# Second-layer MLP up-projection: joining the two token halves into one wide moving operand, and placing the out-projection's scratch inside the joined activation tile

A Trainium2 kernel in Tile, reviewed for correctness before it was run.

## The reference

~~~python
import jax, jax.numpy as jnp
from jax import lax
import numpy as np
D_MODEL = 1024
BATCH = 1
SEQ = 1024
DEPTH = 2
GRID_W = 64
CTX_LEN = 256
N_MIXERS = 2
D_FF = 4 * D_MODEL
CONV_W = 3
ML_HEADS = 8
ML_DV = D_MODEL // ML_HEADS
ML_DQK = ML_DV // 2
ML_QK_COLS = 2 * ML_HEADS * ML_DQK
ML_QKV_COLS = ML_QK_COLS + ML_HEADS * ML_DV
ML_PROJ_COLS = ML_QKV_COLS + ML_HEADS * ML_DV
ML_CHUNK = 128
EPS = 1e-6
N_CONV_LAYERS = (DEPTH + N_MIXERS - 1) // N_MIXERS
N_MLSTM_LAYERS = DEPTH // N_MIXERS
kernel_name = 'hybrid_shortconv_mlstm_dit'
def _rmsnorm(x, w):
    x32 = x.astype(jnp.float32)
    y = x32 * lax.rsqrt(jnp.mean(x32 * x32, axis=-1, keepdims=True) + EPS)
    return y.astype(x.dtype) * w
def _modulate(h, shift, scale):
    return h * (1 + scale) + shift
def _dwconv_centred(u, w, axis):
    n = u.shape[axis]
    half = CONV_W // 2
    pad = [(0, 0)] * u.ndim
    pad[axis] = (half, CONV_W - 1 - half)
    up = jnp.pad(u, pad)
    out = w[0] * lax.slice_in_dim(up, 0, n, axis=axis)
    for j in range(1, CONV_W):
        out = out + w[j] * lax.slice_in_dim(up, j, j + n, axis=axis)
    return out
def _short_conv_mixer(h, w_in, conv_w, w_out, rows):
    bsz, t_len, d = h.shape
    b_gate, c_gate, u = jnp.split(h @ w_in, 3, axis=-1)
    u = c_gate * u
    if rows is None:
        y = _dwconv_centred(u, conv_w, axis=1)
    else:
        y = _dwconv_centred(u.reshape(bsz, rows, GRID_W, d), conv_w, axis=2).reshape(bsz, t_len, d)
    return (b_gate * y) @ w_out
def _sqrelu_mlp(h, w1, w2):
    return jnp.square(jax.nn.relu(h @ w1)) @ w2
def _mlstm_inputs(h, w_qkvo, w_if, b_if, with_o):
    bsz, t_len, _ = h.shape
    p = h @ (w_qkvo if with_o else w_qkvo[:, :ML_QKV_COLS])
    q = p[..., :ML_HEADS * ML_DQK]
    k = p[..., ML_HEADS * ML_DQK:ML_QK_COLS]
    v = p[..., ML_QK_COLS:ML_QKV_COLS]
    o = p[..., ML_QKV_COLS:] if with_o else None
    def heads(a, dh):
        return a.reshape(bsz, t_len, ML_HEADS, dh).transpose(0, 2, 1, 3).astype(jnp.float32)
    q = heads(q, ML_DQK) * (ML_DQK ** -0.5)
    k = heads(k, ML_DQK)
    v = heads(v, ML_DV)
    g = (jnp.einsum('btd,rdg->rbgt', h, w_if) + b_if[:, None, :, None]).astype(jnp.float32)
    ig = g[:, :, :ML_HEADS]
    lf = jax.nn.log_sigmoid(g[:, :, ML_HEADS:])
    return q, k, v, o, ig, lf
def _mlstm_scan(q, k, v, ig, lf, state, with_output):
    bsz, nh, t_len, _ = q.shape
    dv = v.shape[-1]
    nc = t_len // ML_CHUNK
    def chunks(a):
        a = a.reshape(a.shape[:2] + (nc, ML_CHUNK) + a.shape[3:])
        return jnp.moveaxis(a, 2, 0)
    xs = (chunks(q), chunks(k), chunks(v), chunks(ig), chunks(lf))
    tri = jnp.tril(jnp.ones((ML_CHUNK, ML_CHUNK), dtype=bool))
    def body(carry, inp):
        c_mat, n_vec, m = carry
        qc, kc, vc, ic, fc = inp
        b = jnp.cumsum(fc, axis=-1)
        out = None
        if with_output:
            logd = b[..., :, None] - b[..., None, :] + ic[..., None, :]
            logd = jnp.where(tri, logd, -jnp.inf)
            inter = b + m[..., None]
            m_t = jnp.maximum(inter, jnp.max(logd, axis=-1))
            s = jnp.einsum('bhtd,bhsd->bhts', qc, kc) * jnp.exp(logd - m_t[..., None])
            w_inter = jnp.exp(inter - m_t)
            num = jnp.einsum('bhts,bhsv->bhtv', s, vc) + w_inter[..., None] * jnp.einsum('bhtd,bhdv->bhtv', qc, c_mat)
            den = jnp.sum(s, axis=-1) + w_inter * jnp.einsum('bhtd,bhd->bht', qc, n_vec)
            out = num / jnp.maximum(jnp.abs(den), jnp.exp(-m_t))[..., None]
        b_last = b[..., -1]
        dec = b_last[..., None] - b + ic
        m_new = jnp.maximum(b_last + m, jnp.max(dec, axis=-1))
        wk = jnp.exp(dec - m_new[..., None])
        a = jnp.exp(b_last + m - m_new)
        c_new = a[..., None, None] * c_mat + jnp.einsum('bhsd,bhsv->bhdv', kc * wk[..., None], vc)
        n_new = a[..., None] * n_vec + jnp.einsum('bhs,bhsd->bhd', wk, kc)
        return (c_new, n_new, m_new), out
    state, hs = lax.scan(body, state, xs)
    if with_output:
        hs = jnp.moveaxis(hs, 0, 2).reshape(bsz, nh, t_len, dv)
    return hs, state
def _mlstm_readout(h, o, norm_w, w_out):
    bsz, nh, t_len, dv = h.shape
    h = h.transpose(0, 2, 1, 3)
    h = h * lax.rsqrt(jnp.mean(h * h, axis=-1, keepdims=True) + EPS)
    h = h.reshape(bsz, t_len, nh * dv).astype(o.dtype) * norm_w
    return (jax.nn.sigmoid(o) * h) @ w_out
def _mlstm_mixer(hx, hc, w_qkvo, w_if, b_if, norm_w, w_out, ctx_out):
    qx, kx, vx, ox, igx, lfx = _mlstm_inputs(hx, w_qkvo, w_if, b_if, True)
    qc, kc, vc, oc, igc, lfc = _mlstm_inputs(hc, w_qkvo, w_if, b_if, ctx_out)
    bsz = hx.shape[0]
    zero = (jnp.zeros((bsz, ML_HEADS, ML_DQK, ML_DV), jnp.float32),
            jnp.zeros((bsz, ML_HEADS, ML_DQK), jnp.float32),
            jnp.zeros((bsz, ML_HEADS), jnp.float32))
    hx_sum = 0.0
    hc_sum = 0.0
    for r in range(2):
        if r == 0:
            flip = lambda a: a
        else:
            flip = lambda a: jnp.flip(a, axis=2)
        hc_r, st = _mlstm_scan(flip(qc), flip(kc), flip(vc), flip(igc[r]), flip(lfc[r]), zero, ctx_out)
        hx_r, _ = _mlstm_scan(flip(qx), flip(kx), flip(vx), flip(igx[r]), flip(lfx[r]), st, True)
        hx_sum = hx_sum + flip(hx_r)
        if ctx_out:
            hc_sum = hc_sum + flip(hc_r)
    yx = _mlstm_readout(hx_sum, ox, norm_w, w_out)
    yc = _mlstm_readout(hc_sum, oc, norm_w, w_out) if ctx_out else None
    return yx, yc
def setup_inputs(seed: int = 0) -> dict:
    key = jax.random.key(seed)
    ks = jax.random.split(key, 20)
    f32 = jnp.float32
    def nrm(k, shape, fan_in):
        return jax.random.normal(k, shape, f32) * (fan_in ** -0.5)
    x = jax.random.normal(ks[0], (BATCH, SEQ, D_MODEL), f32)
    c = jax.random.normal(ks[1], (BATCH, D_MODEL), f32)
    ctx = jax.random.normal(ks[2], (BATCH, CTX_LEN, D_MODEL), f32)
    c_ctx = jax.random.normal(ks[3], (D_MODEL,), f32)
    norm_w = 1.0 + 0.02 * jax.random.normal(ks[4], (DEPTH, 4, D_MODEL), f32)
    mod_w = nrm(ks[5], (DEPTH, D_MODEL, 6 * D_MODEL), D_MODEL)
    mod_b = 0.01 * jax.random.normal(ks[6], (DEPTH, 6 * D_MODEL), f32)
    mlp_w1 = nrm(ks[7], (DEPTH, D_MODEL, D_FF), D_MODEL)
    mlp_w2 = nrm(ks[8], (DEPTH, D_FF, D_MODEL), D_FF)
    conv_w_in = nrm(ks[9], (N_CONV_LAYERS, D_MODEL, 3 * D_MODEL), D_MODEL)
    conv_w = nrm(ks[10], (N_CONV_LAYERS, CONV_W, D_MODEL), CONV_W)
    conv_w_out = nrm(ks[11], (N_CONV_LAYERS, D_MODEL, D_MODEL), D_MODEL)
    ml_w_qkvo = nrm(ks[12], (N_MLSTM_LAYERS, D_MODEL, ML_PROJ_COLS), D_MODEL)
    ml_w_if = nrm(ks[13], (N_MLSTM_LAYERS, 2, D_MODEL, 2 * ML_HEADS), D_MODEL)
    ig_b = 0.1 * jax.random.normal(ks[14], (N_MLSTM_LAYERS, 2, ML_HEADS), f32)
    fg_b = jnp.linspace(3.0, 6.0, ML_HEADS, dtype=f32) + 0.1 * jax.random.normal(ks[15], (N_MLSTM_LAYERS, 2, ML_HEADS), f32)
    ml_b_if = jnp.concatenate([ig_b, fg_b], axis=-1)
    ml_norm_w = 1.0 + 0.02 * jax.random.normal(ks[16], (N_MLSTM_LAYERS, ML_HEADS * ML_DV), f32)
    ml_w_out = nrm(ks[17], (N_MLSTM_LAYERS, ML_HEADS * ML_DV, D_MODEL), ML_HEADS * ML_DV)
    return {'x': x, 'c': c, 'ctx': ctx, 'c_ctx': c_ctx, 'norm_w': norm_w, 'mod_w': mod_w, 'mod_b': mod_b,
            'mlp_w1': mlp_w1, 'mlp_w2': mlp_w2, 'conv_w_in': conv_w_in, 'conv_w': conv_w,
            'conv_w_out': conv_w_out, 'ml_w_qkvo': ml_w_qkvo, 'ml_w_if': ml_w_if, 'ml_b_if': ml_b_if,
            'ml_norm_w': ml_norm_w, 'ml_w_out': ml_w_out}
def reference(x, c, ctx, c_ctx, norm_w, mod_w, mod_b, mlp_w1, mlp_w2, conv_w_in, conv_w, conv_w_out,
              ml_w_qkvo, ml_w_if, ml_b_if, ml_norm_w, ml_w_out):
    rows = x.shape[1] // GRID_W
    silu_c = jax.nn.silu(c)[:, None, :]
    silu_cc = jax.nn.silu(c_ctx)
    cx = ctx
    for i in range(DEPTH):
        last = i == DEPTH - 1
        kind = i % N_MIXERS
        j = i // N_MIXERS
        nw = norm_w[i]
        mx = jnp.split(silu_c @ mod_w[i] + mod_b[i], 6, axis=-1)
        hx = _modulate(_rmsnorm(x, nw[0]), mx[0], mx[1])
        need_ctx = (not last) or kind == 1
        if need_ctx:
            mc = jnp.split(silu_cc @ mod_w[i] + mod_b[i], 6, axis=-1)
            hc = _modulate(_rmsnorm(cx, nw[0]), mc[0], mc[1])
        if kind == 0:
            yx = _short_conv_mixer(hx, conv_w_in[j], conv_w[j], conv_w_out[j], rows)
            yc = _short_conv_mixer(hc, conv_w_in[j], conv_w[j], conv_w_out[j], None) if not last else None
        else:
            yx, yc = _mlstm_mixer(hx, hc, ml_w_qkvo[j], ml_w_if[j], ml_b_if[j], ml_norm_w[j], ml_w_out[j],
                                  not last)
        x = x + mx[2] * _rmsnorm(yx, nw[1])
        x = x + mx[5] * _rmsnorm(_sqrelu_mlp(_modulate(_rmsnorm(x, nw[2]), mx[3], mx[4]), mlp_w1[i], mlp_w2[i]), nw[3])
        if not last:
            cx = cx + mc[2] * _rmsnorm(yc, nw[1])
            cx = cx + mc[5] * _rmsnorm(_sqrelu_mlp(_modulate(_rmsnorm(cx, nw[2]), mc[3], mc[4]), mlp_w1[i], mlp_w2[i]), nw[3])
    return x
_drawn_inputs = setup_inputs
def setup_inputs(seed=0):
    import zlib
    import numpy as np
    out = dict(_drawn_inputs(seed))
    spreads = {}
    factors = {}
    for name, (base, spread) in spreads.items():
        noise = np.random.default_rng([zlib.crc32(name.encode()), seed]).standard_normal(out[name].shape)
        drawn = base * np.exp(spread * noise) if base else spread * noise
        out[name] = __import__('jax').numpy.asarray(drawn.astype(out[name].dtype))
    for name, factor in factors.items():
        out[name] = (out[name] * factor).astype(out[name].dtype)
    return out
~~~

## The kernel before

This version passed the check below.

Parts that the change does not touch are left out, as marked.

~~~python
from contextlib import ExitStack
import concourse.bass as bass
import concourse.tile as tile
from concourse import mybir
from concourse.masks import make_identity
from concourse._compat import with_exitstack
F32 = mybir.dt.float32
F32R = mybir.dt.float32r
AF = mybir.ActivationFunctionType
ALU = mybir.AluOpType
PSUM = bass.MemoryType.PSUM
P = 128
D = 1024
KD = D // P
CTX = 256
SEQ = 1024
TOK = CTX + SEQ
NT = TOK // P
NCT = CTX // P
DFF = 4096
EPS = 1e-6
HEADS = 8
PASSES = ((0, 0), (0, 1), (1, 0))
C_NORM = 0
C_MODB = 64
C_CONV = 160
C_MLN = 184
C_C = 192
C_GB = 208
N_COLS = 209
# ... lines 31 to 50 left out
):
    nc = tc.nc
    pool = lambda name, **kw: tc.tile_pool(name=name, reuse_waits="tile", **kw)
    cpool = ctx.enter_context(pool("const", bufs=1))
    ident = cpool.tile([P, P], F32, name="ident")
    make_identity(nc, ident)
    cols = cpool.tile([P, N_COLS], F32, name="cols")
    nc.sync.dma_start(cols, cols_in)
    sel = cpool.tile([4, 2], F32, name="sel")
    nc.vector.tensor_add(sel, ident[0:4, 0:4:2], ident[0:4, 1:4:2])
    mhalf = cpool.tile([P, 8], F32, name="mhalf")
    nc.gpsimd.memset(mhalf, -0.5)
    AB = cpool.tile([P, 2, 2, 2, 2, 8], F32, name="AB")
    hold = {}
    def new_hT(es):
        hold["hT"] = es.enter_context(pool("hT", bufs=1, side="right")).tile([P, KD, 2, TOK], F32R, name="hT")
# ... lines 67 to 80 left out
    NA = 8
    ring = {"n": 0, "slots": []}
    def set_ring(extra=None, n=0, first=0):
        ring["slots"] = [(ringA, i) for i in range(NA)] + [(extra, NA + i) for i in range(n)]
        ring["n"] = first
    def slot(shape):
        pl, i = ring["slots"][ring["n"] % len(ring["slots"])]
        ring["n"] += 1
        return pl.tile(shape, F32R, tag=f"w{i}", name=f"w{i}")
# ... lines 90 to 94 left out
    def load_w(src, rp=rawp):
        n = src.shape[-1]
        raw = rp.tile([P, 1024], F32, tag="raw", name="raw")[:, 0:n]
# ... lines 98 to 114 left out
    sig = small.tile([P, 16], F32, tag="sig", name="sig", bufs=1)
    nc.scalar.activation(sig, cols[:, C_C : C_C + 16], AF.Sigmoid)
    sil = cpool.tile([P, 16], F32, name="sil")
    nc.vector.tensor_mul(sil, sig, cols[:, C_C : C_C + 16])
    c4 = cpool.tile([P, KD, 4], F32R, name="c4")
    sil4 = cpool.tile([P, KD, 4], F32, name="sil4")
    nc.gpsimd.memset(sil4, 0.0)
    DIRECT = (0, 1, 2, 3)
# ... lines 123 to 127 left out
    def mod_cols(l, p, src, nv, tp):
# ... lines 129 to 136 left out
        cc = small.tile([P, 2, 8], F32, tag="cc", name="cc", bufs=2)
# ... lines 138 to 141 left out
        g = small.tile([P, 2, 8], F32, tag="cc", name="g", bufs=2)
        nc.vector.tensor_mul(g[:, 0:nv], cc[:, 0:nv], nw)
        pt = tp.tile([P, 512], F32, tag="tp", name="pg")
        nc.tensor.transpose(pt[0 : 8 * nv, 0:P], g[:, 0:nv].rearrange("p v k -> p (v k)"), ident)
        gr = small.tile([16, P], F32, tag="gr", name="gr", bufs=1)
        nc.scalar.copy(gr[0 : 8 * nv], pt[0 : 8 * nv, 0:P])
        nc.sync.dma_start(gate_d[l, n, 0:nv].rearrange("v (k c) -> (v k) c", c=P), gr[0 : 8 * nv])
    def mod_chunk(kk, tp, P0, rps):
        srcs = [mod0[kk, :, h * 1024 : (h + 1) * 1024] for h in range(2)]
        ps = tp.tile([P, 512], F32, tag="tp", name="mod")
        if kk in DIRECT:
            ws = [rps[h].tile([P, 1024], F32, tag="raw", name="raw") for h in range(2)]
# ... lines 154 to 168 left out
        row = P0.tile([4, 256], F32, tag="row", name="row")
# ... lines 170 to 177 left out
        cc = small.tile([P, 2], F32, tag="cc0", name="cc0", bufs=2)
        nc.vector.tensor_add(cc, ps[:, 258:260], mb(1))
        nc.vector.scalar_tensor_tensor(AB[:, 0, 0, 0, :, kk], cc, 1.0, nw, ALU.add, ALU.mult)
    def mod_dve(l, p, tp, MD):
        nv = 2 if l == 0 or p < 2 else 1
        ac = [MD.tile([P, D], F32, tag=f"macc{v}", name="macc") for v in range(nv)]
        for k in range(KD):
            raw = MD.tile([P, D], F32, tag="mraw", name="mraw", bufs=2)
# ... lines 186 to 192 left out
        mc = small.tile([P, 2, 8], F32, tag="mc", name="mc", bufs=2)
        def column(v):
            for h in range(2):
                pt = tp.tile([P, 512], F32, tag="tp", name="pm")
# ... lines 197 to 205 left out
    def rstd_of(ss, n, scale=1.0 / D):
        r = small.tile([P, 8], F32, tag="rstd", name="rstd", bufs=8)
# ... lines 208 to 210 left out
    def unit(xt, xn, jk):
        ss = small.tile([P, 1], F32, tag="ss", name="ss")
# ... lines 213 to 215 left out
    def pre_norm(xts, xns, junk, t, l, n, T, tp):
# ... lines 217 to 219 left out
        W = nt * P
# ... lines 221 to 223 left out
        def rest(tp=tp, tag="tp"):
            for k0 in range(0, KD, per):
                pt = tp.tile([P, 512], F32, tag=tag, name="pt")
                val = T.tile([P, per, W], F32, tag="val", name="val")
# ... lines 228 to 243 left out
    def post_norm(ys, xsrc, G, T, tt):
        xt = T.tile([P, D], F32, tag="xt", name="xt")
        nc.sync.dma_start(xt, xsrc)
        ss = small.tile([P, 2], F32, tag="ss2", name="ss2")
        for h in range(2):
            nc.scalar.activation(tt[:, h * 512 : (h + 1) * 512], ys[h], AF.Square, accum_out=ss[:, h : h + 1])
        s1 = small.tile([P, 1], F32, tag="ss", name="s1")
# ... lines 251 to 257 left out
    class Gates:
        def __init__(self, T, l, n):
            self.T, self.l, self.n, self.v = T, l, n, None
        def __call__(self, t):
            v = 1 if t < NCT else 0
            if v != self.v:
                self.v = v
                self.G = self.T.tile([P, D], F32, tag="G", name="G", bufs=1)
                nc.sync.dma_start(self.G, gate_d[self.l, self.n, v].partition_broadcast(P))
            return self.G
    PIECE = {1: 0, 2: 1, 4: 2, 5: 3, 6: 4, 7: 5, 3: 6}
# ... lines 269 to 273 left out
    def pre_norm2(xns, t, l, tp):
        v = 1 if t < NCT else 0
        def rest(A, c0, pl, tag, m):
            for k0 in range(0, 4, m):
                val, S = [pl.tile([P, 4, m, P], F32, tag=tag, name=nm, bufs=4 if l and m == 1 else 3) for nm in ("val2", "S2")]
                for kk in range(m):
                    pt = tp.tile([P, 512], F32, tag="tp", name="pt2")
# ... lines 281 to 285 left out
                    for j in range(2):
                        k = k0 + kk + 4 * j
                        nc.scalar.activation(
                            val[:, 1:3, kk] if j else val[:, 0::3, kk],
                            pt[:, j * 256 : (j + 1) * 256].rearrange("p (i c) -> p i c", c=P),
                            AF.Identity,
# ... lines 292 to 295 left out
                for src, i0, n in ((val, 0, 3), (S, 3, 4)):
                    d = A[:, i0 : i0 + n, :, k0 : k0 + m, c0 : c0 + P]
                    nc.scalar.copy(d[:, :, 0], src[:, 0:n])
                    nc.vector.tensor_sub(d[:, :, 1], src[:, 0:n], d[:, :, 0].bitcast(F32))
        return rest
    def out_proj(l, zsrc, held, wsrc, tiles, xsrc, xdst, T, X, Z, acc, tp, G, A, early):
        ws = [load_w(wsrc[k * P : (k + 1) * P, :]) for k in range(3)]
        later, xns, left = None, [], []
        for t in tiles:
            zs = Z.tile([P, 2, KD, P], F32R, tag="zs", name="zs")
            last = held(t)
            nz = KD - len(last)
            zt = (Z if l else rawp).tile([P, nz * P if l else 1024], F32, tag="zt" if l else "raw", name="zt")
            zt = zt[:, 0 : nz * P].rearrange("p (k c) -> p k c", c=P)
            nc.sync.dma_start(zt, zsrc(t))
            parts = [(slice(0, nz), zt)] + [(slice(nz + i, nz + i + 1), a.unsqueeze(1)) for i, a in enumerate(last)]
            for k, src in parts:
                nc.scalar.copy(zs[:, 0, k], src)
                nc.vector.tensor_sub(zs[:, 1, k], src, zs[:, 0, k].bitcast(F32))
            while len(ws) < KD:
                k = len(ws)
                ws.append(load_w(wsrc[k * P : (k + 1) * P, :]))
            ps = [acc.tile([P, 512], F32, tag="acc", name=f"op{h}") for h in range(2)]
            for k in range(KD):
                for h in range(2):
                    for i, (a, b) in enumerate(PASSES):
                        nc.tensor.matmul(
                            ps[h],
                            zs[:, a, k, :],
                            ws[k][b][:, h * 512 : (h + 1) * 512],
                            start=(k == 0 and i == 0),
                            stop=(k == KD - 1 and i == 2),
                        )
            if later is not None:
                later()
            tt = X.tile([P, D], F32, tag="xn", name="tt", bufs=4)
            xt = post_norm(ps, xsrc(t), G(t), T, tt)
            nc.sync.dma_start(xdst(t), xt)
            later = None
            ss = small.tile([P, 1], F32, tag="ss", name="ss")
            nc.scalar.activation(tt, xt, AF.Square, accum_out=ss)
            r = rstd_of(ss, 1)
            nc.vector.tensor_scalar(tt, xt, r[:, 0:1], None, ALU.mult)
            xns.append(tt)
            if len(xns) == 2:
                i = (t - tiles[0]) // 2
                rest = pre_norm2(xns, t - 1, l, tp)
                xns = []
                if i < early:
                    later = lambda rest=rest, i=i: rest(A, i * P, T, "xt", 2)
                else:
                    left.append(lambda A, rest=rest, i=i: rest(A, (i - early) * P, X, "vs", 1))
        return left
    NQ = DFF // P // 2
    def up_weights(l, q, M=None):
        raw = []
        for j in range(2):
            r = rawp.tile([P, 1024], F32, tag="raw", name="raw")
            nc.sync.dma_start(r, w1[l, 2 * q + j])
            raw.append(r)
        (b11, b21), (b12, b22) = [(r[:, 0:512], r[:, 512:1024]) for r in raw]
        if M is None:
            tw = rawp.tile([P, 1024], F32, tag="raw", name="tw0")
            t2, t3 = tw[:, 0:512], tw[:, 512:1024]
        else:
            t2, t3 = [M.tile([P, 512], F32, tag="tw", name="tw", bufs=2) for _ in range(2)]
# ... lines 362 to 367 left out
        w[7] = piece(t3)
        w[2] = piece(b21)
        w[3] = piece(b22)
        nc.vector.tensor_sub(b21, b21, t2)
        w[4] = piece(b21)
        return w
    def up_group(l, q, w, A, n, c0, pl, acc):
        def prod(ps, i, first):
            for k in range(4):
                for j, (a, b) in enumerate(PASSES):
                    nc.tensor.matmul(
                        ps,
                        w[i][:, a, k * P : (k + 1) * P],
                        A[:, PIECE[i], b, k, :],
                        start=(first and k == 0 and j == 0),
                        stop=(k == 3 and j == 2),
                        skip_group_check=not first,
                    )
        bank = lambda nm: acc.tile([P, 512], F32, tag="acc", name=nm)[:, 0:n]
        st = pl.tile([P, 7, n], F32, tag="st7", name="st7", bufs=1)
        r11, r12, r22, c21, u2 = [st[:, i] for i in (0, 1, 2, 5, 6)]
        X, Y, Z, W = bank("psX"), bank("psY"), bank("psZ"), bank("psW")
        add = nc.vector.tensor_add
        prod(X, 1, True)
        nc.scalar.copy(u2, X)
        prod(Y, 6, True)
        add(u2, Y, u2)
        prod(Z, 5, True)
        add(r22, Z, u2)
        prod(W, 7, True)
        add(r22, W, r22)
        prod(X, 2, False)
        prod(Z, 3, False)
        prod(W, 4, False)
        nc.scalar.activation(r11, X, AF.Relu)
        add(r12, Z, u2)
        add(c21, W, u2)
        nc.scalar.activation(r11, r11, AF.Square)
        for c in (r22, r12, c21):
            nc.scalar.activation(c, c, AF.Relu)
            nc.scalar.activation(c, c, AF.Square)
        add(st[:, 3], c21, r22)
        nc.vector.tensor_sub(st[:, 4], st[:, 3], r11)
        nc.vector.tensor_sub(st[:, 5], r11, c21)
        nc.vector.tensor_sub(st[:, 6], r12, st[:, 4])
        nc.sync.dma_start(hid_d[l, :, q, :, c0 : c0 + n].rearrange("s p n -> p s n"), st)
    def down_sums(l, k, M):
        r = []
        for j in range(2):
            r.append(M.tile([P, 1024], F32, tag=f"rw{j}", name="rw", bufs=1))
            nc.sync.dma_start(r[j], w2[l, (2 * k + j) * P : (2 * k + j + 1) * P, :])
        (b11, b12), (b21, b22) = [(x[:, 0:512], x[:, 512:1024]) for x in r]
        t3 = M.tile([P, 512], F32, tag="tw", name="t3", bufs=2)
        sub = nc.vector.tensor_sub
        sub(t3, b22, b12)
        sub(b12, b12, b11)
        sub(b22, b22, b12)
        sub(b21, b21, b22)
        nc.sync.dma_start(t_d[l, k, :, 3], t3)
        nc.sync.dma_start(t_d[l, k, :, 2], b12)
        nc.sync.dma_start(t_d[l, k, :, 0:2], r[1].rearrange("p (a b) -> p a b", a=2))
    def mlp_up(l, As, sX, left, S1, acc):
        (A0, n0), (A1, n1) = As
        w = up_weights(l, 0)
        up_group(l, 0, w, A0, n0, 0, S1, acc)
        w = up_weights(l, 1)
        for f in left:
            f(A1)
        up_group(l, 1, w, A0, n0, 0, S1, acc)
        sX.close()
        with pool("M", bufs=1, side="right") as M:
            up_group(l, 1, w, A1, n1, n0, M, acc)
            w = up_weights(l, 0, M)
            up_group(l, 0, w, A1, n1, n0, M, acc)
            sums_due = 0
            for q in range(2, NQ):
                w = up_weights(l, q, M)
                for _ in range(2 if q in (6, 10) else 1):
                    down_sums(l, sums_due, M)
                    sums_due += 1
                both = [(A0, n0, 0, S1), (A1, n1, n0, M)]
                for A, n, c0, pl in both if q < NQ - 1 else both[::-1]:
                    up_group(l, q, w, A, n, c0, pl, acc)
    def mlp_down(l, pairs, xsrc, finish, T, H, Y, acc, G):
        NP = len(pairs)
        quarter = lambda nm: Y.tile([P, NP, 512], F32, name=nm)
        p1, u2, u4, c22 = quarter("p1"), quarter("u2"), quarter("u4"), quarter("c22")
        def w_piece(i, k):
            row = lambda j: w2[l, (2 * k + j) * P : (2 * k + j + 1) * P, :]
            src = {1: row(0)[:, 0:512], 2: row(1)[:, 0:512], 3: row(1)[:, 512:1024]}
            r = rawp.tile([P, 1024], F32, tag="raw", name="raw2")[:, 0:512]
            nc.sync.dma_start(r, src[i] if i in src else t_d[l, k, :, {4: 0, 6: 1, 5: 2, 7: 3}[i]])
            return piece(r)
        def h_piece(src, shape):
            n = shape[0] * (shape[1] if len(shape) > 1 else 1)
            r = H.tile([P, NP * P], F32, tag="hr", name="hr", bufs=3)[:, 0:n]
            h = H.tile([P, 2, NP * P], F32R, tag="hp", name="hp", bufs=4)[:, :, 0:n]
            dst = r if len(shape) == 1 else r.rearrange("p (k c) -> p k c", c=P)
            nc.sync.dma_start(dst, src)
            nc.scalar.copy(h[:, 0], r)
            nc.vector.tensor_sub(h[:, 1], r, h[:, 0].bitcast(F32))
            return h
        def mm(ps, h, o, w, first, last):
            for j, (a, b) in enumerate(PASSES):
                nc.tensor.matmul(
                    ps, h[:, a, o : o + P], w[:, b], start=(first and j == 0), stop=(last and j == 2)
                )
        add = nc.vector.tensor_add
        def evict(i, p, ps):
            if i == 1:
                nc.scalar.copy(p1[:, p], ps)
            elif i == 6:
                add(u2[:, p], ps, p1[:, p])
            elif i == 5:
                add(u4[:, p], ps, u2[:, p])
            elif i == 7:
                add(c22[:, p], ps, u4[:, p])
                add(u2[:, p], ps, u2[:, p])
            elif i == 4:
                add(u2[:, p], ps, u2[:, p])
                todo.append(lambda: done(pairs[p][1], [u2[:, p], c22[:, p]]))
            elif i == 2:
                add(p1[:, p], ps, p1[:, p])
            else:
                add(u4[:, p], ps, u4[:, p])
                todo.append(lambda: done(pairs[p][0], [p1[:, p], u4[:, p]]))
        def done(t, ys):
            tt = T.tile([P, D], F32, tag="tmp", name="tt")
            xt = post_norm(ys, xsrc(t), G(t), T, tt)
            nxt = finish(t, xt, tt)
            if nxt is not None:
                rests.append(nxt)
        def step():
# ... lines 501 to 505 left out
        for i in (1, 6, 5, 7, 4, 2, 3):
            ps = [acc.tile([P, 512], F32, tag="acc", name="psd") for _ in pairs]
            full = NQ // 2 if i == 3 else NQ
            for k in range(full):
                w = w_piece(i, k)
                h = h_piece(hid_d[l, PIECE[i], k, :, 0 : NP * P], [NP * P])
                for p in range(NP):
                    mm(ps[p], h, p * P, w, k == 0, k == NQ - 1)
                if k % 3 != 2:
                    step()
            if full < NQ:
                ws = [w_piece(i, k) for k in range(full, NQ)]
                for p in range(NP):
                    for k0 in range(full, NQ, 4):
                        src = hid_d[l, PIECE[i], k0 : k0 + 4, :, p * P : (p + 1) * P].rearrange("k p n -> p k n")
                        h = h_piece(src, [4, P])
                        for k in range(k0, k0 + 4):
                            mm(ps[p], h, (k - k0) * P, ws[k - full], False, k == NQ - 1)
                    evict(i, p, ps[p])
                    if p:
                        step()
                        step()
            else:
                for p in range(NP):
                    evict(i, p, ps[p])
        while todo:
            todo.pop(0)()
        return rests
    def tok(a):
        return lambda t: a[t * P : (t + 1) * P, :]
    def src0(t):
        return cx[t * P : (t + 1) * P, :] if t < NCT else x[(t - NCT) * P : (t - NCT + 1) * P, :]
    GROUPS = ((0, 256), (256, 512), (768, 512))
    all_tiles = list(range(NT))
    x_tiles = all_tiles[NCT:]
    sT = ExitStack()
    new_hT(sT)
    T = sT.enter_context(pool("T0", bufs=2, side="right"))
    with ExitStack() as s0:
        sB = ExitStack()
        ringB = sB.enter_context(pool("ringB", bufs=1))
        set_ring(ringB, 8)
        zlast = sB.enter_context(pool("zlast", bufs=1)).tile([P, TOK], F32, name="zlast")
        sC = ExitStack()
        C = sC.enter_context(pool("conv", bufs=2))
        def conv_c(psc, n):
            c = C.tile([P, 512], F32, tag="c", name="c")
            nc.scalar.copy(c[:, 0:n], psc[:, 0:n])
            return c
        def conv_y(psu, c, m, t0, n):
            cw = [cols[:, C_CONV + j * 8 + m : C_CONV + j * 8 + m + 1] for j in range(3)]
            u = C.tile([P, 512], F32, tag="u", name="u", bufs=1)
            nc.vector.tensor_mul(u[:, 0:n], psu[:, 0:n], c[:, 0:n])
            y = C.tile([P, 512], F32, tag="y", name="y")
            row = CTX if t0 == 0 else 64
            ur = u[:, 0:n].rearrange("p (r w) -> p r w", w=row)
            yr = y[:, 0:n].rearrange("p (r w) -> p r w", w=row)
            nc.scalar.activation(y[:, 0:n], u[:, 0:n], AF.Identity, scale=cw[1])
            nc.vector.scalar_tensor_tensor(
                yr[:, :, 1:row], ur[:, :, 0 : row - 1], cw[0], yr[:, :, 1:row], ALU.mult, ALU.add
            )
            nc.vector.scalar_tensor_tensor(
                yr[:, :, 0 : row - 1], ur[:, :, 1:row], cw[2], yr[:, :, 0 : row - 1], ALU.mult, ALU.add
            )
            return y
        def conv_z(psb, y, m, t0, n):
            z = zlast[:, t0 : t0 + n] if m == KD - 1 else C.tile([P, 512], F32, tag="z", name="z")[:, 0:n]
            nc.vector.tensor_mul(z, psb[:, 0:n], y[:, 0:n])
            if m < KD - 1:
                nc.sync.dma_start(zd[m, :, t0 : t0 + n], z)
        def conv_mm(w, t0, n, name):
            ps = acc.tile([P, 512], F32, tag="acc", name=name)
            mm_feat(ps[:, 0:n], w, t0, n)
            return ps
        with pool("P0", bufs=2) as P0:
            junk = P0.tile([P, D], mybir.dt.bfloat16, tag="junk", name="junk", bufs=1)
            xt0 = []
            def fetch(tiles):
                for t in tiles:
                    tag, bufs = (("xt", 2), ("xt", 2), ("tmp", 3), ("tmp", 3), ("tmp", 3), ("G", 1))[t % 6]
                    xt = T.tile([P, D], F32, tag=tag, name="xt0", bufs=bufs)
                    nc.sync.dma_start(xt, src0(t))
                    xt0.append(xt)
            def modulated(kk):
                pt = tp.tile([P, 512], F32, tag="tp", name="pt0")
                for t in range(4):
                    nc.tensor.transpose(pt[:, t * P : (t + 1) * P], xt0[t][:, kk * P : (kk + 1) * P], ident)
                val = T.tile([P, 512], F32, tag="val", name="val0")
# ... lines 594 to 605 left out
            ps0 = [[acc.tile([P, 512], F32, tag="acc", name=f"ps0{g}{i}") for i in range(3)] for g in range(2)]
# ... lines 607 to 618 left out
            for kk in range(KD):
                ring["slots"] = slots[6:]
                mod_chunk(kk, tp, P0, (rawp, P0))
                if kk < 2:
                    fetch((2 * kk, 2 * kk + 1))
# ... lines 624 to 649 left out
            for t in range(4, NT, 2):
                if t > 4:
                    fetch((t, t + 1))
                pre_norm(xt0[t : t + 2], xt0[t : t + 2], [junk, junk], t, 0, 0, T, tp)()
                c = conv_c(conv_mm(ws[0], t * P, 256, "psc"), 256)
                y = conv_y(conv_mm(ws[1], t * P, 256, "psu"), c, 0, t * P, 256)
                conv_z(conv_mm(ws[2], t * P, 256, "psb"), y, 0, t * P, 256)
        with pool("MD", bufs=1) as MD:
            mods = [(0, 2), (1, 2), (0, 3), (1, 3), (0, 4), (1, 4), (0, 5), (1, 5), (1, 0), (1, 1)]
            state = {"slot": 0, "due": 2, "done": []}
            def tick():
                if state["slot"] >= state["due"]:
                    if state["done"]:
                        state["done"].pop(0)()
                    if mods and not state["done"]:
                        state["due"] += 4 if mods[0][0] == 1 and mods[0][1] > 1 else 7
                        state["done"] = mod_dve(*mods.pop(0), tp, MD)
                state["slot"] += 1
            for m in range(1, KD):
# ... lines 669 to 677 left out
        sC.close()
        sA = ExitStack()
        A0 = sA.enter_context(pool("A0", bufs=1, side="right")).tile([P, 7, 2, 4, 384], F32R, name="A0")
        sX, sT = ExitStack(), ExitStack()
        X = sX.enter_context(pool("X", bufs=2, side="right"))
        T = sT.enter_context(pool("T", bufs=3, side="right"))
        with pool("Z", bufs=2) as Z:
            left = out_proj(
                0, lambda t: zd[0 : KD - 1, :, t * P : (t + 1) * P].rearrange("k p t -> p k t"),
                lambda t: [zlast[:, t * P : (t + 1) * P]], cout,
                all_tiles, src0, tok(xd[0]), T, X, Z, acc, tp, Gates(T, 0, 0), A0, 3,
            )
        sB.close()
        sT.close()
        set_ring()
        with pool("S1", bufs=1) as S1, pool("A1", bufs=1) as pA1:
            A1 = pA1.tile([P, 7, 2, 4, 256], F32R, name="A1")
            mlp_up(0, ((A0, 384), (A1, 256)), sX, left, S1, acc)
        sA.close()
    sH, sT = ExitStack(), ExitStack()
    new_hT(sH)
    T = sT.enter_context(pool("T1", bufs=2, side="right"))
    with pool("Y", bufs=1) as Y, pool("H", bufs=1) as H:
        def finish(t, xt, tt):
            if t >= NCT:
                nc.sync.dma_start(tok(xd[1])(t), xt)
            return pre_norm([xt], [tt], [tt], t, 1, 0, T, tp)
        pend = mlp_down(
            0, [(t, t + 1) for t in range(0, NT, 2)], tok(xd[0]), finish, T, H, Y, acc, Gates(T, 0, 1)
        )
    set_ring(None, 0, 4)
    PG = ((0, 256), (256, 384), (640, 384), (1024, 256))
    R = 40
    HP = 1500
    f0, f1 = slice(0, 8), slice(32, 40)
    ch = lambda t: t.rearrange("r (c s) -> r c s", s=P)
    sG = ExitStack()
    sgp = sG.enter_context(pool("sg", bufs=2))
    with ExitStack() as s1:
        K1 = s1.enter_context(pool("K1", bufs=1))
        pr = s1.enter_context(pool("pair", bufs=2))
        acol = K1.tile([P, 8, 2, 8], F32, name="acol")
        wkcol = K1.tile([P, NT, 2, 8], F32, name="wkcol")
        flcol = K1.tile([P, 8, 2, 8], F32, name="flcol")
        adb = K1.tile([P, HEADS, NT], F32, name="adb")
        mask = K1.tile([P, 2, P], F32, name="mask")
        lower, upper = slice(0, 64), slice(64, P)
        qz = K1.tile([P, 2, SEQ], F32, name="qz")
# ... lines 726 to 728 left out
        NEG = -1e30
        nc.gpsimd.affine_select(mask[:, 0], mask[:, 0], pattern=[[1, P]], compare_op=ALU.is_ge, fill=NEG, base=0, channel_multiplier=-1)
        nc.gpsimd.affine_select(mask[:, 1], mask[:, 1], pattern=[[-1, P]], compare_op=ALU.is_ge, fill=NEG, base=0, channel_multiplier=1)
        zall = pr.tile([P, TOK], F32, tag="V", name="zall")
        gcol = pr.tile([P, NT, 4, 32], F32, tag="kT", name="gcol")
        nc.gpsimd.memset(gcol, 0.0)
        GP = 288
        def gate_rows():
            for i in range(0, NT, 4):
                n = min(4, NT - i)
                pt = acc.tile([P, 512], F32, tag="acc", name="ptz")
# ... lines 740 to 746 left out
        class Pair:
            def __init__(self, j):
                self.j = j
                self.kT = pr.tile([P, TOK], F32, tag="kT", name="kT")
                self.V = pr.tile([P, NT, 2, 129], F32, tag="V", name="V")
                nc.gpsimd.memset(self.V[:, :, :, 128:129], 1.0)
                self.g, self.per = (GP, 3) if j == 0 else (256, 4)
                with tc.high_priority(offset=HP if j == 0 else 0):
                    self.w = load_w(wk[j])
                    n = self.per * self.g
                    src = wvg if j == 0 else wv[j - 1]
                    self.wv = [load_w(src[:, i : min(i + n, KD * self.g)]) for i in range(0, KD * self.g, n)]
            def k(self, groups, ps_pool=tp, tag="tp"):
                def unit(t0, n):
                    ps = ps_pool.tile([P, 512], F32, tag=tag, name="psk")
                    mm_feat(ps[:, 0:n], self.w, t0, n)
                    nc.scalar.copy(self.kT[:, t0 : t0 + n], ps[:, 0:n])
                return [lambda g=g: unit(*g) for g in groups]
            def v(self, tiles):
                def unit(t):
                    ps = tp.tile([P, 512], F32, tag="tp", name="psv")
# ... lines 768 to 777 left out
                    if self.g > 256:
                        nc.scalar.copy(gcol[:, t, :, 0:8], ps[:, 256:GP].rearrange("p (g c) -> p g c", g=4))
                return [lambda t=t: unit(t) for t in tiles]
            def q(self):
                w = {}
                def unit(t0, n):
                    if not w:
                        w[0] = load_w(wq[self.j])
                    ps = tp.tile([P, 512], F32, tag="tp", name="psq")
                    mm_feat(ps[:, 0:n], w[0], t0, n)
                    for hh, r in enumerate((lower, upper)):
                        nc.scalar.activation(
                            qz[r, hh, t0 - CTX : t0 - CTX + n], ps[r, 0:n], AF.Identity, scale=0.125
                        )
                return [lambda g=g: unit(*g) for g in XG]
        def run(units):
            for u in units:
                u()
        class OutGate:
            def __init__(self, h):
                self.h, self.done = h, False
            def units(self):
# ... lines 800 to 803 left out
            def unit(self, i):
                if i == 0:
                    self.w = load_w(wo[self.h])
                    self.sg = sgp.tile([P, SEQ], F32, tag="sg", name="sg")
                if i % 2 == 0:
                    self.ps = tp.tile([P, 512], F32, tag="tp", name="pso")
# ... lines 810 to 821 left out
        class Spread:
            def __init__(self, units, steps):
                self.units, self.n, self.steps, self.done, self.i = units, len(units), steps, 0, 0
            def __call__(self):
# ... lines 826 to 829 left out
        XG = ((256, 512), (768, 512))
# ... lines 831 to 839 left out
        with pool("gates", bufs=1, side="right") as gp:
            lf = gp.tile([R, TOK], F32, name="lf")
            nc.sync.dma_start(lf, zall[64 : 64 + R])
            l1 = gp.tile([R, TOK], F32, name="l1")
# ... lines 844 to 847 left out
            msk = gp.tile([R, TOK], F32, name="msk")
# ... lines 849 to 851 left out
            b = gp.tile([R, TOK], F32, name="b")
            m = gp.tile([R, TOK], F32, name="m")
# ... lines 854 to 864 left out
            a = gp.tile([R, TOK], F32, name="a")
            nc.vector.tensor_sub(a, zall[0:R], b)
            M_ = gp.tile([R, TOK], F32, name="M_")
            nc.vector.tensor_sub(M_, m, b)
            ml = gp.tile([R, NT], F32, name="ml")
            mp = gp.tile([R, NT], F32, name="mp")
            ad = gp.tile([R, NT], F32, name="ad")
            adst = gp.tile([R, NT], F32, name="adst")
# ... lines 873 to 905 left out
            for src, dst, c0 in ((wkr, wkcol, 0), (a, acol, NCT), (m, flcol, NCT)):
                pt = acc.tile([P, 512], F32, tag="acc", name="ptg")
# ... lines 908 to 915 left out
        sts = [hp.tile([P, NT, 2, 129], F32, name=f"st{i}", bufs=1) for i in range(2)]
# ... lines 917 to 919 left out
        def states(pair, step):
            j = pair.j
            for c in range(NT):
                pk = acc.tile([P, 512], F32, tag="acc", name="pk")
                nc.tensor.transpose(pk[:, 0:P], pair.kT[:, c * P : (c + 1) * P], ident)
                kk = hp.tile([P, 2, 2, 64], F32, tag="kk", name="kk")
# ... lines 926 to 947 left out
        class Head:
            def __init__(self, pair, hh):
                self.pair, self.hh, self.h = pair, hh, 2 * pair.j + hh
                self.qw = hp.tile([P, SEQ], F32, tag="qw", name="qw")
# ... lines 952 to 954 left out
            def begin(self):
# ... lines 956 to 958 left out
                self.ssq = small.tile([P, 8], F32, tag="ssq", name="ssq", bufs=4)
            def fetch(self, c):
                row = hp.tile([P, 2, P], F32, tag="row", name="row", bufs=3)
                nc.sync.dma_start(row, nm_d[:, self.h, c * P : (c + 1) * P].partition_broadcast(P))
                self.rows[c] = row
            def front(self, c):
                h = self.h
                Dc = hp.tile([P, 2, P], F32, tag="pm", name="pm", bufs=3)
# ... lines 967 to 969 left out
                po = acc.tile([P, 512], F32, tag="acc", name="po")
                g = c + NCT
                nc.tensor.matmul(
                    po[:, 0:P], self.pair.kT[:, g * P : (g + 1) * P], qz[:, self.hh, c * P : (c + 1) * P],
# ... lines 974 to 977 left out
            def back(self, c, po, pm):
                if c == 0:
                    self.hb = hp.tile([P, 8, P], F32, tag="hb", name="hb")
                g = c + NCT
                o = po[:, 128:386].rearrange("p (d v) -> p d v", d=2)
                steps = (g - 1, NT - g)
# ... lines 984 to 988 left out
                dn = small.tile([P, 2], F32, tag="dn", name="dn")
# ... lines 990 to 992 left out
                h1 = hp.tile([P, P], F32, tag="h1", name="h1")
                nc.scalar.activation(h1, o[:, 0, 0:P], AF.Identity, scale=dn[:, 0:1])
                nc.vector.scalar_tensor_tensor(self.hb[:, c], o[:, 1, 0:P], dn[:, 1:2], h1, ALU.mult, ALU.add)
                nc.scalar.activation(h1, self.hb[:, c], AF.Square, accum_out=self.ssq[:, c : c + 1])
            def out_gate(self):
                return self.gate.units()
            def read_out(self):
                hb, sg, h = self.hb, self.gate.sg, self.h
                r = rstd_of(self.ssq, 8, 1.0 / P)
                for i in range(0, 8, 4):
# ... lines 1003 to 1005 left out
                for i in range(2):
                    pt = acc.tile([P, 512], F32, tag="acc", name="pth")
# ... lines 1008 to 1010 left out
                    nc.vector.scalar_tensor_tensor(
                        sg[:, sl], pt, cols[:, C_MLN + h : C_MLN + h + 1], sg[:, sl], ALU.mult, ALU.mult
                    )
                if h < HEADS - 2:
                    nc.sync.dma_start(gd[h], sg)
        def attend(pair, heads, step):
            items = [(h, c) for h in heads for c in range(8)]
# ... lines 1018 to 1020 left out
            for i, (hd, c) in enumerate(items):
                cur = nxt_
                if i + 3 < len(items):
                    items[i + 3][0].fetch(items[i + 3][1])
                if i + 1 < len(items):
                    nxt_ = items[i + 1][0].front(items[i + 1][1])
                step()
                hd.back(c, *cur)
        NPR = HEADS // 2
        rest = lambda heads: [u for hd in heads for u in hd.out_gate() + [hd.read_out]]
        heads, old = [], []
        for j in range(NPR):
# ... lines 1033 to 1038 left out
            if j == 0:
                units = nxt.v(all_tiles) + nxt.q()
                states(pair, Spread(units[0:3], NT))
                units = units[3:]
            else:
                states(pair, Spread(rest(old if j < NPR - 1 else old[0:1]), NT))
                if j < NPR - 1:
                    nxt = Pair(j + 1)
# ... lines 1047 to 1051 left out
            attend(pair, heads, Spread(units, 16))
        run(last[2:])
        heads[1].read_out()
        sgs = [hd.gate.sg for hd in heads]
    sH.close()
    sA, sX, sT = ExitStack(), ExitStack(), ExitStack()
    A0 = sA.enter_context(pool("A2", bufs=1, side="right")).tile([P, 7, 2, 4, 256], F32R, name="A2")
    X = sX.enter_context(pool("X2", bufs=2, side="right"))
    T = sT.enter_context(pool("T2", bufs=3, side="right"))
    with pool("Z2", bufs=2) as Z, pool("ringB2", bufs=1) as ringB:
        set_ring(ringB, 8)
        left = out_proj(
            1, lambda t: gd[0 : KD - 2, :, (t - NCT) * P : (t - NCT + 1) * P].rearrange("k p t -> p k t"),
            lambda t: [sg[:, (t - NCT) * P : (t - NCT + 1) * P] for sg in sgs], wmo,
            x_tiles, tok(xd[1]), tok(xd[2]), T, X, Z, acc, tp, Gates(T, 1, 0), A0, 2,
        )
    sG.close()
    sT.close()
    set_ring()
    with pool("S3", bufs=1) as S1, pool("A3", bufs=1) as pA1:
        A1 = pA1.tile([P, 7, 2, 4, 256], F32R, name="A3")
        mlp_up(1, ((A0, 256), (A1, 256)), sX, left, S1, acc)
    sA.close()
    with pool("T3", bufs=2, side="right") as T, pool("Y2", bufs=1) as Y, pool("H2", bufs=1) as H:
        def finish2(t, xt, tt):
            for h in range(2):
                sl = slice(h * 512, (h + 1) * 512)
                nc.sync.dma_start(out[(t - NCT) * P : (t - NCT + 1) * P, sl], xt[:, sl])
        mlp_down(
            1, [(t, t + 1) for t in range(NCT, NT, 2)], tok(xd[2]), finish2, T, H, Y, acc, Gates(T, 1, 1)
        )
def lay_out(inputs):
    import numpy as np
    f = lambda n: np.asarray(inputs[n])
    kc = lambda a: a.reshape(-1, P).T
    feat = lambda w, n: np.ascontiguousarray(
        w.reshape(KD, P, -1, n).transpose(2, 1, 0, 3).reshape(-1, P, KD * n)
    )
# ... lines 1090 to 1108 left out
    return {
# ... lines 1110 to 1122 left out
        "wvg": np.ascontiguousarray(np.concatenate([wv[0], gates], axis=2).reshape(P, KD * 288)),
        "wmo": f("ml_w_out")[0],
    }
def kernel(**inputs):
    import numpy as _np
    import concourse.bacc as _bacc
    import concourse.tile as _tile
    from concourse import mybir as _mybir
    from concourse.bass_utils import run_bass_kernel_spmd as _run
    nc = _bacc.Bacc("TRN2", target_bir_lowering=False, num_devices=1, dynamic_dma_scratch_size=1024)
    arrays, args = {}, {}
    for name, a in lay_out(inputs).items():
        a = _np.ascontiguousarray(a)
        arrays[f"in_{name}_dram"] = a
        args[name] = nc.dram_tensor(f"in_{name}_dram", a.shape, _mybir.dt.from_np(a.dtype), kind="ExternalInput").ap()
    out = nc.dram_tensor("out_0_dram", (SEQ, D), F32, kind="ExternalOutput").ap()
    with _tile.TileContext(nc) as tc:
        hybrid_kernel(tc, *args.values(), out)
    r = _run(nc, [arrays], core_ids=[0])
    return r.results[0]["out_0_dram"].reshape(1, SEQ, D)
~~~

## The change

For layer 1 the two 256-column activation tiles become one tile `A` of shape `[P, 2, 7, 2, 4, 256]`. From `q = 2` on, each matmul can then stream 512 columns under one weight load instead of 256 twice. Until the second half receives its activations, its memory serves through `Parts` as the extra weight slots and z buffers of `out_proj`, replacing the pools `Z2` and `ringB2`. The hidden sums leave through three separate tiles and two stores, so that the first three pieces go out while the other four are computed. The last phase opens `H2` before `Y2`.

~~~diff
--- before.py
+++ after.py
@@ -370,23 +370,23 @@
         w[3] = piece(b22)
         nc.vector.tensor_sub(b21, b21, t2)
         w[4] = piece(b21)
         return w
-    def up_group(l, q, w, A, n, c0, pl, acc):
+    def up_group(l, q, w, A, n, c0, tiles, acc):
         def prod(ps, i, first):
             for k in range(4):
                 for j, (a, b) in enumerate(PASSES):
                     nc.tensor.matmul(
-                        ps,
+                        ps if len(A.shape) == 5 else ps.rearrange("p (g c) -> p g c", g=2),
                         w[i][:, a, k * P : (k + 1) * P],
-                        A[:, PIECE[i], b, k, :],
+                        A[:, PIECE[i], b, k, :] if len(A.shape) == 5 else A[:, :, PIECE[i], b, k, :],
                         start=(first and k == 0 and j == 0),
                         stop=(k == 3 and j == 2),
                         skip_group_check=not first,
                     )
         bank = lambda nm: acc.tile([P, 512], F32, tag="acc", name=nm)[:, 0:n]
-        st = pl.tile([P, 7, n], F32, tag="st7", name="st7", bufs=1)
-        r11, r12, r22, c21, u2 = [st[:, i] for i in (0, 1, 2, 5, 6)]
+        st, u2, sa, sb = tiles(n)
+        r11, r12, r22, c21 = [sa[:, i] for i in range(3)] + [sb[:, 2]]
         X, Y, Z, W = bank("psX"), bank("psY"), bank("psZ"), bank("psW")
         add = nc.vector.tensor_add
         prod(X, 1, True)
         nc.scalar.copy(u2, X)
@@ -405,13 +405,31 @@
         nc.scalar.activation(r11, r11, AF.Square)
         for c in (r22, r12, c21):
             nc.scalar.activation(c, c, AF.Relu)
             nc.scalar.activation(c, c, AF.Square)
-        add(st[:, 3], c21, r22)
-        nc.vector.tensor_sub(st[:, 4], st[:, 3], r11)
-        nc.vector.tensor_sub(st[:, 5], r11, c21)
-        nc.vector.tensor_sub(st[:, 6], r12, st[:, 4])
-        nc.sync.dma_start(hid_d[l, :, q, :, c0 : c0 + n].rearrange("s p n -> p s n"), st)
+        dst = lambda i, k: hid_d[l, i:k, q, :, c0 : c0 + n].rearrange("s p n -> p s n")
+        if st is None:
+            nc.sync.dma_start(dst(0, 3), sa)
+        add(sb[:, 0], c21, r22)
+        nc.vector.tensor_sub(sb[:, 1], sb[:, 0], r11)
+        nc.vector.tensor_sub(sb[:, 2], r11, c21)
+        nc.vector.tensor_sub(sb[:, 3], r12, sb[:, 1])
+        if st is None:
+            nc.sync.dma_start(dst(3, 7), sb)
+        else:
+            nc.sync.dma_start(dst(0, 7), st)
+    def one_tile(pl):
+        def tiles(n):
+            st = pl.tile([P, 7, n], F32, tag="st7", name="st7", bufs=1)
+            return st, st[:, 6], st[:, 0:3], st[:, 3:7]
+        return tiles
+    def three_tiles(pl):
+        def tiles(n):
+            u2 = pl.tile([P, 512], F32, tag="u2", name="u2s")[:, 0:n]
+            sa = pl.tile([P, 3, 512], F32, tag="sa", name="sa")[:, :, 0:n]
+            sb = pl.tile([P, 4, 512], F32, tag="sb", name="sb")[:, :, 0:n]
+            return None, u2, sa, sb
+        return tiles
     def down_sums(l, k, M):
         r = []
         for j in range(2):
             r.append(M.tile([P, 1024], F32, tag=f"rw{j}", name="rw", bufs=1))
@@ -425,30 +443,34 @@
         sub(b21, b21, b22)
         nc.sync.dma_start(t_d[l, k, :, 3], t3)
         nc.sync.dma_start(t_d[l, k, :, 2], b12)
         nc.sync.dma_start(t_d[l, k, :, 0:2], r[1].rearrange("p (a b) -> p a b", a=2))
-    def mlp_up(l, As, sX, left, S1, acc):
-        (A0, n0), (A1, n1) = As
+    def mlp_up(l, A0, A1, both, sX, left, S1, acc):
+        n0, n1 = A0.shape[-1], A1.shape[-1]
         w = up_weights(l, 0)
-        up_group(l, 0, w, A0, n0, 0, S1, acc)
+        up_group(l, 0, w, A0, n0, 0, one_tile(S1), acc)
         w = up_weights(l, 1)
         for f in left:
             f(A1)
-        up_group(l, 1, w, A0, n0, 0, S1, acc)
+        up_group(l, 1, w, A0, n0, 0, one_tile(S1), acc)
         sX.close()
         with pool("M", bufs=1, side="right") as M:
-            up_group(l, 1, w, A1, n1, n0, M, acc)
+            tiles = one_tile(M) if both is None else three_tiles(M)
+            up_group(l, 1, w, A1, n1, n0, tiles, acc)
             w = up_weights(l, 0, M)
-            up_group(l, 0, w, A1, n1, n0, M, acc)
+            up_group(l, 0, w, A1, n1, n0, tiles, acc)
             sums_due = 0
             for q in range(2, NQ):
                 w = up_weights(l, q, M)
                 for _ in range(2 if q in (6, 10) else 1):
                     down_sums(l, sums_due, M)
                     sums_due += 1
-                both = [(A0, n0, 0, S1), (A1, n1, n0, M)]
-                for A, n, c0, pl in both if q < NQ - 1 else both[::-1]:
-                    up_group(l, q, w, A, n, c0, pl, acc)
+                if both is not None:
+                    up_group(l, q, w, both, n0 + n1, 0, tiles, acc)
+                    continue
+                groups = [(A0, n0, 0, one_tile(S1)), (A1, n1, n0, tiles)]
+                for A, n, c0, t in groups if q < NQ - 1 else groups[::-1]:
+                    up_group(l, q, w, A, n, c0, t, acc)
     def mlp_down(l, pairs, xsrc, finish, T, H, Y, acc, G):
         NP = len(pairs)
         quarter = lambda nm: Y.tile([P, NP, 512], F32, name=nm)
         p1, u2, u4, c22 = quarter("p1"), quarter("u2"), quarter("u4"), quarter("c22")
@@ -530,8 +552,26 @@
                     evict(i, p, ps[p])
         while todo:
             todo.pop(0)()
         return rests
+    class Parts:
+        def __init__(self, flat):
+            self.flat, self.end, self.at, self.n = flat, 0, {}, {}
+        def tile(self, shape, dtype, tag=None, name=None):
+            size, bufs = 1, 2 if tag in ("zs", "zt") else 1
+            for s in shape[1:]:
+                size *= s
+            if tag not in self.at:
+                self.at[tag], self.n[tag] = self.end, 0
+                self.end += size * bufs
+            o = self.at[tag] + self.n[tag] % bufs * size
+            self.n[tag] += 1
+            t = self.flat[:, o : o + size]
+            if dtype != F32R:
+                t = t.bitcast(dtype)
+            if len(shape) == 4:
+                t = t.rearrange("p (a k c) -> p a k c", a=shape[1], k=shape[2])
+            return t
     def tok(a):
         return lambda t: a[t * P : (t + 1) * P, :]
     def src0(t):
         return cx[t * P : (t + 1) * P, :] if t < NCT else x[(t - NCT) * P : (t - NCT + 1) * P, :]
@@ -691,9 +731,9 @@
         sT.close()
         set_ring()
         with pool("S1", bufs=1) as S1, pool("A1", bufs=1) as pA1:
             A1 = pA1.tile([P, 7, 2, 4, 256], F32R, name="A1")
-            mlp_up(0, ((A0, 384), (A1, 256)), sX, left, S1, acc)
+            mlp_up(0, A0, A1, None, sX, left, S1, acc)
         sA.close()
     sH, sT = ExitStack(), ExitStack()
     new_hT(sH)
     T = sT.enter_context(pool("T1", bufs=2, side="right"))
@@ -1054,26 +1094,25 @@
         heads[1].read_out()
         sgs = [hd.gate.sg for hd in heads]
     sH.close()
     sA, sX, sT = ExitStack(), ExitStack(), ExitStack()
-    A0 = sA.enter_context(pool("A2", bufs=1, side="right")).tile([P, 7, 2, 4, 256], F32R, name="A2")
+    A = sA.enter_context(pool("A2", bufs=1, side="right")).tile([P, 2, 7, 2, 4, 256], F32R, name="A2")
     X = sX.enter_context(pool("X2", bufs=2, side="right"))
     T = sT.enter_context(pool("T2", bufs=3, side="right"))
-    with pool("Z2", bufs=2) as Z, pool("ringB2", bufs=1) as ringB:
-        set_ring(ringB, 8)
-        left = out_proj(
-            1, lambda t: gd[0 : KD - 2, :, (t - NCT) * P : (t - NCT + 1) * P].rearrange("k p t -> p k t"),
-            lambda t: [sg[:, (t - NCT) * P : (t - NCT + 1) * P] for sg in sgs], wmo,
-            x_tiles, tok(xd[1]), tok(xd[2]), T, X, Z, acc, tp, Gates(T, 1, 0), A0, 2,
-        )
+    parts = Parts(A[:, 1].rearrange("p s a k c -> p (s a k c)"))
+    set_ring(parts, 8)
+    left = out_proj(
+        1, lambda t: gd[0 : KD - 2, :, (t - NCT) * P : (t - NCT + 1) * P].rearrange("k p t -> p k t"),
+        lambda t: [sg[:, (t - NCT) * P : (t - NCT + 1) * P] for sg in sgs], wmo,
+        x_tiles, tok(xd[1]), tok(xd[2]), T, X, parts, acc, tp, Gates(T, 1, 0), A[:, 0], 2,
+    )
     sG.close()
     sT.close()
     set_ring()
-    with pool("S3", bufs=1) as S1, pool("A3", bufs=1) as pA1:
-        A1 = pA1.tile([P, 7, 2, 4, 256], F32R, name="A3")
-        mlp_up(1, ((A0, 256), (A1, 256)), sX, left, S1, acc)
+    with pool("S3", bufs=1) as S1:
+        mlp_up(1, A[:, 0], A[:, 1], A, sX, left, S1, acc)
     sA.close()
-    with pool("T3", bufs=2, side="right") as T, pool("Y2", bufs=1) as Y, pool("H2", bufs=1) as H:
+    with pool("T3", bufs=2, side="right") as T, pool("H2", bufs=1) as H, pool("Y2", bufs=1) as Y:
         def finish2(t, xt, tt):
             for h in range(2):
                 sl = slice(h * 512, (h + 1) * 512)
                 nc.sync.dma_start(out[(t - NCT) * P : (t - NCT + 1) * P, sl], xt[:, sl])
~~~

## The check

The check is the build for the chip, then a run in the instruction-level simulator with its race detector on. The run must end, and the outputs must be finite and agree with the reference within bounds. The ways it can end:

A. it passes
B. a data race: two accesses to the same memory (SBUF, PSUM or DRAM) that nothing orders, a PSUM bank conflict among them
C. a semaphore race: a wait that different increments can meet, or an increment or clear that is not ordered with a wait and can change what the wait sees
D. deadlock or hang: instructions wait on each other for ever, whether the build finds the cycle, the simulator stops, or the run times out
E. NaN or inf turns up in an output or on the way
F. wrong values: finite, but they differ from the reference by more than the check allows
G. a read of memory that was never written or still holds another tile's data, or an access out of bounds
H. the build refuses the kernel: no space, an operand or instruction that the hardware rules do not allow, or a check of the builder such as low-precision accumulation
I. the chip stops the program with an error

## The review, before the run

**Scratch inside `A[:, 1]` (most doubtful).** The half holds 7·2·4·256 = 14336 words per partition. `Parts` hands out:
- `zs`: 2·8·128 = 2048 words, two buffers, 4096.
- `zt`: 6·128 = 768 words, two buffers, 1536.
- `w8`..`w15`: 1024 words each, 8192.

The total is 13824, so it fits. The eight `load_w` calls in `out_proj` each take a high and a low slot. That is 16 slots, exactly 8 in `ringA` plus 8 in `Parts`, so no weight is overwritten between token tiles. The callers pass only `tag` and `name`, which `Parts.tile` accepts. The 4-D rearrange gives `zs` its shape `[P, 2, 8, 128]`.

**Ordering inside that tile.** There are no slot releases here, so overlap tracking on the one tile must order everything. The `zs` writes of token tile t+2 follow the matmuls that read tile t. The `f(A1)` writes follow the last matmuls that read the weights stored there. All are slices of the tracked tile `A`, and the bitcast view keeps the 4-byte element size and offsets. Coarse tracking would only serialise.

**Stale contents.** `left` holds the closures for i = 2 and 3, which write columns 0:128 and 128:256. Each covers all four k and all seven pieces (`val` 0–2, `S` 3–6), high and low. All of `A[:, 1]` is rewritten before a group reads it as activations.

**Dtype.** `zt` is an F32 DMA into memory declared F32R, through `t.bitcast(dtype)`. No matmul reads those bytes before an F32R copy or subtract rewrites them. A builder rule that judges F32R producers per whole tile could object. This is the main build risk.

**Wide matmul.** `A[:, :, PIECE[i], b, k, :]` is `[P, 2, 256]` with a step of 14336 elements, within the 16-bit step field. The output is `[P, 2, 256]` over 512 fp32 words, exactly one PSUM bank as the Trainium skill's PSUM page allows. Start and stop flags are unchanged. Half g lands in columns 256g, matching `c0 = 0` and `c0 = n0` of the separate groups.

**Piece mapping.** The old `st` 0–2 are `sa` 0–2 and the old `st` 3–6 are `sb` 0–3. `c21` stays at piece 5. In `one_tile`, `u2` is still `st[:, 6]`, overwritten only after its last reader. In `three_tiles`, `u2` is separate. The store `dst(0, 3)` is issued after the ReLU and square of all three pieces, and `sa` is not written again in that group.

**Slots.** `u2`, `sa` and `sb` have one buffer each. Every release depends only on earlier code, namely the last `add` with `u2`, the sums into `sb` that read `sa`, and the two stores. No cycle forms. The PSUM request stays at four banks per group.

**Space.** In the layer-1 `out_proj` the large pieces are about 112 KiB for `A`, 24 for `X2`, 16 for `T2`, 8 for `sg` and 32 for `ringA`, near 192 KiB. The unchanged layer-0 phase needs about 207 KiB of the same kinds (84 + 22 + 16 + 16 + 32 + 5 + 32) beside the same raw and constant pools, and it built. Later, `M` grows to about 28 KiB after `X2` closes, which also fits. Right-side pools close in stack order: T2, X2, M, then A2.

**Layer 0 and last phase.** `both is None` keeps the old two-group path and the reversed order at the last q. Swapping `H2` and `Y2` changes their addresses, and with them which earlier users their tiles wait for. The `hid_d` reads are of single pieces, each on one side of the split between the two stores.

**Numerics.** The products and their accumulation order are unchanged.

Least trust: the F32 `zt` view inside the F32R tile, and after it the reliance on overlap tracking within one tile.

A 68%, B 6%, C 1%, D 5%, E 1%, F 4%, G 3%, H 11%, I 1%.

Forecast: A

## The result

The version passed the check. It also gave the right result on a Trainium2 chip.

## Why

**Scratch inside `A[:, 1]`.** `Parts` has no pool slots and no releases. The order of reuse therefore rests on the fact that each view it returns, `t = self.flat[:, o : o + size]`, is a slice of the tracked tile `A`. A third `zs` reuses the words of the first, and must wait for the matmuls that read the first. The writes of `f(A1)` must wait for the last `out_proj` matmuls that read weights or z data there. The race detector found no unordered pair, which is what tracking of these views, the bitcast one included, would give. Whether it does so by region or for the whole tile is not shown.

**Size.** One half holds 7·2·4·256 = 14336 words. Two `zs` buffers take 4096, two `zt` buffers 1536, and eight 1024-word weight slots 8192. That makes 13824, with 512 to spare. The slot shape sits in lines left out, so 1024 words is an inference from `ws[k][b][:, h * 512 : (h + 1) * 512]`. A third `zs` buffer would have run past the half (not run).

**Leaving the scratch.** `set_ring()` stands after `out_proj` and before `mlp_up`, so `up_weights` draws its weight slots from `ringA` alone. Without it, later weights would land in memory that is about to hold activations. Three-dimensional slots would also come back flat, since `Parts.tile` reshapes only for `len(shape) == 4` (not run).

**No stale words.** `early` is 2, so the pairs with i = 2 and 3 go to `left` and write columns 0:128 and 128:256. Each writes pieces 0–2 from `val` and 3–6 from `S`, high and low, for all four k. The loop `f(A1)` comes before the first group that reads `A1`. A missed piece among 0–5 would have left finite old weights or z data there, which means wrong values and no NaN. Piece 6 also holds the 512 spare words at the end, which `Parts` never writes, so missing it would have meant a read of words that nothing had written through `A` (not run).

**Wide operand.** `A[:, :, PIECE[i], b, k, :]` is `[P, 2, 256]`. The dimension of two steps 14336 elements along the same partition, inside a row of 28672. The Trainium skill's SBUF page takes partitions from dim 0 alone and treats later dims as element steps, so this is legal. The output is 512 fp32 words, one PSUM bank. Half g goes to columns 256g, which are the `c0` values of the two separate groups.

**Two stores.** `dst(0, 3)` reads `sa` after its last write. What follows reads `sa` through `r11`, `r12` and `r22` without writing it, and writes `sb`. Old pieces 3–6 are `sb` 0–3, and `c21` is `sb[:, 2]`, the old piece 5. Had `c21` been among the pieces sent first, its later overwrite would have had to wait for that store. `u2` has its own tile here. In `one_tile` it is still `st[:, 6]`, overwritten only after its last reader.

**Space.** In `out_proj` the old `A2`, `Z2` and `ringB2` took 56 + 22 + 32 = 110 KiB, and the new `A2` takes 112. In `mlp_up`, `M` grows from about 19 to 28 KiB, after `X2` with about 24 has closed. The build accepted both.

**F32 view in an F32R tile.** `t.bitcast(dtype)` lets a DMA put fp32 data there. The build accepted it. What rule it applies is not shown.

The evidence settles that this version passes the check and gave the right result, not how much slack each place has. Without tracking on that tile, no slot release would order the reuse.

## On a chip

For this version the result on a Trainium2 chip is reported right, so the simulator's main open point, whether the ordering and the wide strided operand hold on silicon, is supported as far as that one report goes; a right result does not by itself exclude a race that did not show. It says nothing about speed, nor about how many runs were made. This rests on the reported result alone; no timing is shown.

## The review in hindsight

The forecast was right. The deciding step was the one under "Ordering inside that tile": "All are slices of the tracked tile `A`". It names what has to order the reuse once the pools' releases are gone. The counts "The total is 13824, so it fits" and "All of `A[:, 1]` is rewritten before a group reads it as activations" closed the bounds and stale-data cases.

One step was looser than it reads. "The eight `load_w` calls in `out_proj` each take a high and a low slot" is stated as read, but most of the body of `load_w` lies in lines left out, so it was an inference. The space argument compared with layer 0, which holds; a closer comparison is the same phase before the change: 110 KiB of pools against 112 KiB now. The review also did not name the `set_ring()` before `mlp_up`, which ends the use of `Parts` slots in time.

The 11% on the build was put mainly on the F32 view in the F32R tile. The build accepted that view.

## What to carry to other kernels

When scratch is moved out of pools into an idle part of a long-lived tile, check four things: the sum of sizes times buffers, that every reuse goes through views of the tracked tile, where the scratch use ends, and that the real contents overwrite every word before they are read. When two tiles are joined for a wider matmul, work out the new dimension's step within the partition row and the output words against one PSUM bank. When one store is split in two, check that nothing writes the first part again after its store is issued.
